# A change to a kernel

A Trainium2 kernel in Tile. Each change is traced through the code before it is run; then its result is given, and at the end why.

## The inputs

From the reference program:

~~~python
D_MODEL = 2048
BATCH = 1
SEQ = 256
DEPTH = 1
CHUNK = 64
CONV_W = 3
D_CONV = D_MODEL
N_HEADS = 16
N_KV_HEADS = 4
HEAD_DIM = 128
GROUP = N_HEADS // N_KV_HEADS
D_ATTN = N_HEADS * HEAD_DIM
D_KV = N_KV_HEADS * HEAD_DIM
IDX_HEADS = 16
IDX_DIM = 64
IDX_W_SCALE = (IDX_HEADS * IDX_DIM) ** -0.5
TOPK_MAX = 256
Q_BLOCK = 128
D_FF = 5632
ALPHA = (2.0 * DEPTH) ** 0.25
BETA = (8.0 * DEPTH) ** -0.25
LN_EPS = 1e-5
N_MOD = 6
_IN_SIZES = (D_CONV, D_CONV, D_CONV,
             D_ATTN, D_KV, D_KV,
             IDX_HEADS * IDX_DIM, IDX_DIM, IDX_HEADS,
             D_MODEL, D_MODEL)
D_IN = sum(_IN_SIZES)
kernel_name = "hybrid_shortconv_dsa_convffn_deepnorm_adaln"
_first_inputs = setup_inputs
_narrow_inputs = setup_inputs
~~~

The reference program's inputs, by name, type and shape:

~~~text
x: float32 [1, 256, 2048]
c: float32 [1, 2048]
w_cond: float32 [1, 2048, 12288]
b_cond: float32 [1, 12288]
w_in: float32 [1, 2048, 14416]
conv_a: float32 [1, 3, 2048]
idx_kn_g: float32 [1, 64]
idx_kn_b: float32 [1, 64]
w_a: float32 [1, 2048, 2048]
w_b: float32 [1, 2048, 2048]
w_o: float32 [1, 2048, 2048]
ln1_g: float32 [1, 2048]
ln1_b: float32 [1, 2048]
w_up: float32 [1, 2048, 11264]
conv_f: float32 [1, 3, 5632]
w_down: float32 [1, 5632, 2048]
ln2_g: float32 [1, 2048]
ln2_b: float32 [1, 2048]
~~~

## The kernel

This version passes the check below. Parts that the changes do not touch are left out, as marked.

~~~python
from contextlib import ExitStack
import numpy as np
import concourse.bass as bass
import concourse.tile as tile
from concourse import mybir
from concourse._compat import with_exitstack
from concourse.masks import make_identity
F32 = mybir.dt.float32
F32R = mybir.dt.float32r
AF = mybir.ActivationFunctionType
ALU = mybir.AluOpType
AX = mybir.AxisListType
P = 128
D = 2048
S = 256
KB = D // P
NT = S // P
G4 = 4
# ... lines 19 to 21 left out
HEADS, KVH, HD = 16, 4, 128
IH, IDIM = 16, 64
TOPK = 64
CHUNK = 64
EPS = 1e-5
ALPHA = 2.0 ** 0.25
LOGIT_SCALE = HD ** -0.5
IDX_SCALE = (IH * IDIM) ** -0.5
NEG = -3.0e38
# ... lines 31 to 37 stand in the diff
C_B, C_C, C_H, C_Q, C_K, C_V, C_QI, C_KI, C_GA, C_GB = (
    0, 2048, 4096, 6144, 8192, 8704, 9216, 10240, 10320, 12368)
class Step:
    def __init__(self, src, mm, after, width, cond, hold, by_hand):
        self.src, self.mm, self.after, self.width = src, mm, after, width
        self.cond, self.hold, self.by_hand = cond, hold, by_hand
        self.r = self.w = None
class Load:
    def __init__(self, src, width, use):
        self.src, self.width, self.use = src, width, use
@with_exitstack
def hybrid_block(ctx: ExitStack, tc: tile.TileContext, t, out):
    nc = tc.nc
    PSUM = bass.MemoryType.PSUM
    const = ctx.enter_context(tc.tile_pool(name="const", bufs=1))
    wts = ctx.enter_context(tc.tile_pool(name="wts", bufs=1))
    acts = ctx.enter_context(tc.tile_pool(name="acts", bufs=1))
    tmp = ctx.enter_context(tc.tile_pool(name="tmp", bufs=1))
    psum = ctx.enter_context(tc.tile_pool(name="psum", bufs=1, space=PSUM))
    stream = []
    def step(src, mm=None, after=None, width=D, cond=0.0, hold=None, by_hand=False):
        s = Step(src, mm, after, width, cond, hold, by_hand)
        stream.append(s)
        return s
    def do(f, *a):
        stream.append(lambda: f(*a))
# ... lines 64 to 69 left out
    def act(name, dt=F32):
        return acts.tile([P, G4, S], dt, tag="act", bufs=25, name=name)
    def rows_tile(name):
        return acts.tile([P, NT, 512], F32, tag="act", bufs=25, name=name)
    def bank(name):
        return psum.tile([P, 512], F32, tag="mm", bufs=5, name=name)
    def abank(name):
        return psum.tile([P, 512], F32, tag="at", bufs=3, name=name)
    def raw(src, width=D):
        r = wts.tile([P, D], F32, tag="raw", bufs=LOADS, name="raw")
        nc.sync.dma_start(r[:, :width], src)
        return r
    def upper(s, r):
        n = s.width
        hi = wts.tile([P, D], F32R, tag="hi", bufs=4, name="hi")
        nc.scalar.copy(hi[:, :n], r[:, :n])
        s.r, s.w = r, (hi,)
    def lower(s):
        n, r, (hi,) = s.width, s.r, s.w
# ... lines 89 to 99 stand in the diff
    class Split:
        def __init__(self, name):
            self.name, self.tiles = name, []
        def pair(self, b):
            if b // 2 == len(self.tiles):
                self.tiles.append(acts.tile([P, 2, 2, S], F32R, tag="act", bufs=25, name=f"{self.name}{b}"))
            return self.tiles[b // 2]
        def parts(self, b):
            x = self.pair(b)
            return x[:, b % 2, 0, :], x[:, b % 2, 1, :]
        def both(self, b):
            return self.pair(b)[:, b % 2].rearrange("p a b -> p (a b)")
    def wstat(ps, w, x, m=P):
        hi, lo = w
        for k in range(KB):
            wh, wl = hi[:, k * m:(k + 1) * m], lo[:, k * m:(k + 1) * m]
            nc.tensor.matmul(ps, wh, x.both(k), start=k == 0, stop=k == KB - 1, skip_group_check=True)
# ... lines 117 to 122 stand in the diff
        hi, lo = w
        for c in range(0, 512, cols):
            y = ps[:, c:c + cols]
            for i in range(G4):
                xh, xl = x.parts(b0 + i)
                o = i * 512 + c
                wh, wl = hi[:, o:o + cols], lo[:, o:o + cols]
                a, z = first and i == 0, last and i == G4 - 1
# ... lines 131 to 188 stand in the diff
    def later_dot():
        return dot(*later.pop(0))
    u = Split("u")
    xt = {}
    def xload(g, a=0, b=G4):
# ... lines 194 to 226 stand in the diff
    dst = qi + [kT, vt] + q + [x for pair in zip(cc, ch) for x in pair]
    assert len(dst) == NSEG
    by_token = [3, *range(8, NSEG)]
    def seg_blocks(ps, w, k, i, n, c, first, last):
        hi, lo = w
        xh, xl = u.parts(k)
        a = slice(i * n + c * P, i * n + (c + 1) * P)
        nc.tensor.matmul(ps, hi[:, a], xh, start=first, stop=False, skip_group_check=True)
        nc.tensor.matmul(ps, hi[:, a], xl, start=False, stop=False, skip_group_check=True)
        nc.tensor.matmul(ps, lo[:, a], xh, start=False, stop=last, skip_group_check=True)
    def seg_tokens(ps, w, k0, k1, n, first=True, last=True):
        hi, lo = w
        for m in range(NT):
            s = slice(m * P, (m + 1) * P)
            for k in range(k0, k1):
                xh, xl = u.parts(k)
                a = slice((k - k0) * n, (k - k0 + 1) * n)
                nc.tensor.matmul(ps[m], xh[:, s], hi[:, a], start=first and k == k0, stop=False)
                nc.tensor.matmul(ps[m], xh[:, s], lo[:, a], start=False, stop=False)
                nc.tensor.matmul(ps[m], xl[:, s], hi[:, a], start=False, stop=last and k == k1 - 1)
    def seg_unit(sg, j, w, ps):
        k0, k1, u0, _, n = SEGS[sg]
# ... lines 249 to 255 left out
    def seg_end(sg, j, ps):
        k0, _, u0, _, n = SEGS[sg]
        x = dst[u0 + j * n // 512]
        for h, p in enumerate(ps):
            if n == 256 and u0 + j * n // 512 in by_token:
                y, p = x[:, :, j % 2 * 256:(j % 2 + 1) * 256], p.rearrange("p (a b) -> p a b", a=2)
            else:
                b = h if n == 512 else j % 2
                y = flat(x)[:, b * 512:(b + 1) * 512]
            if k0 == 0:
                nc.scalar.copy(y, p)
            else:
                nc.vector.tensor_add(y, y, p)
    made = [0]
    def ahead(k):
# ... lines 271 to 344 stand in the diff
            rs = tmp.tile([P, 1], F32, tag="rs", bufs=2, name="rs")
            nc.vector.bn_stats(st, pn[:, :64])
            nc.vector.bn_aggr(mv, st)
# ... lines 348 to 485 stand in the diff
            k0, k1, u0, _, n = SEGS[sg]
            def mm(w, sg=sg, k0=k0, k1=k1, n=n, ps=ps):
                if sg == 5:
                    ps += [bank("s"), bank("s")]
                seg_tokens(ps, w, k0, k1, n, sg == 5, sg == 6)
# ... lines 491 to 499 stand in the diff
        def mm(w, ps=ps):
            ps.append(bank("cb"))
# ... lines 502 to 513 stand in the diff
            def mm(w, g=g):
                if g == 0:
# ... lines 516 to 522 stand in the diff
            if n == 0:
                sg.append(rows_tile("sg"))
# ... lines 525 to 557 stand in the diff
    st = tmp.tile([P, NT, 8, 6], F32, tag="stats", bufs=1, name="st1")
    u2 = Split("u2")
    def gate_rows():
        gm.extend(flat(x)[:, h * 512:(h + 1) * 512] for x in (act("gm"), act("gm")) for h in range(2))
        row_of(mod[:, 2, :], gm)
    def residual(c):
        v.append(rows_tile(f"v{c}"))
        xrs.append(rows_tile(f"xr{c}"))
        nc.sync.dma_start(xrs[c], t["x"][:, :, c * 512:(c + 1) * 512])
    def gated_rows(c, n, p, cols=512):
        for h in range(0, 512, cols):
            a = slice(h, h + cols)
            y = v[c][:, n, a]
            nc.vector.tensor_mul(y, gm[c][:, a], p[:, a])
            nc.vector.scalar_tensor_tensor(y, xrs[c][:, n, a], ALPHA, y, op0=ALU.mult, op1=ALU.add)
            for i in range(h, h + cols, 256):
                nc.vector.bn_stats(st[:, n, (c * 512 + i) // 256, :], v[c][:, n, i:i + 256])
    def moments(st, n):
        mv = tmp.tile([P, 2], F32, tag="mv", bufs=2, name="mv")
        rs = tmp.tile([P, 1], F32, tag="rs", bufs=2, name="rs")
        nc.vector.bn_aggr(mv, st[:, n].rearrange("p a b -> p (a b)"))
        rstd(rs, mv[:, 1:2])
        return mv[:, 0:1], rs
    def offset(mean, rs):
# ... lines 582 to 587 stand in the diff
        pm = []
        for g in range(4 if c < 3 else 1):
            def mm(w, g=g, pm=pm):
                if g == 0:
                    pm += [bank("m0"), bank("m1")]
# ... lines 593 to 599 stand in the diff
        nc.vector.tensor_mul(ab[:, 1, :], ln1[:, 1, :], mod[:, 4, :])
        nc.vector.tensor_add(ab[:, 1, :], ab[:, 1, :], mod[:, 3, :])
    do(gains)
    po = pm
    ends = [step(t["w_o"][12 + g]) for g in (1, 2, 3)]
    def normed(n, rs, off, on_act):
        for g in range(KB // G4):
# ... lines 607 to 614 left out
    def modulated2(n, g, ps):
        x = tmp.tile([P, G4, P], F32, tag="rl", bufs=3, name="u2")
        for i in range(G4):
# ... lines 618 to 622 left out
            else:
                nc.scalar.activation(x[:, i, :], ps[:, i * P:(i + 1) * P], AF.Identity,
                                     scale=ab[:, 0, k:k + 1], bias=ab[:, 1, k:k + 1])
# ... lines 626 to 628 left out
        hi, lo = w[:, :, 0, n * P:(n + 1) * P], w[:, :, 1, n * P:(n + 1) * P]
# ... lines 630 to 645 left out
        pts = [abank("zT"), abank("zT"), abank("zT"), bank("zT")]
# ... lines 647 to 686 left out
    def output(n):
# ... lines 688 to 691 left out
        for c in range(4):
            y = v[c][:, n, :]
            nc.vector.scalar_tensor_tensor(y, y, rs, ln2[c][:, 1, :], op0=ALU.mult, op1=ALU.add)
            nc.sync.dma_start(out[n * P:(n + 1) * P, c * 512:(c + 1) * 512], y)
    def channel(h, f, f0, hold):
        pa, pg, y = [], [], []
        def mm_a(w):
            pa.append(bank("ha"))
# ... lines 700 to 708 stand in the diff
            if f > 0:
                wstat(pg[0], w, u2)
                return
            hi, lo = w
            for k in range(KB):
                nc.tensor.matmul(pg[0], hi[:, k * P:(k + 1) * P], u2.both(k), start=k == 0, stop=False,
                                 skip_group_check=True)
            for k in range(KB):
                nc.tensor.matmul(pg[0][:, :S], lo[:, k * P:(k + 1) * P], u2.parts(k)[0], start=False,
# ... lines 718 to 726 stand in the diff
            stream.append(up1)
        else:
            step(t["w_up"][NFF + f], mm_g, after_g, cond=0.37, hold=hold)
    def down_rows(c, n, p, half, cols=512):
        for i in range(0, 512, cols):
            a = slice(i, i + cols)
            x = v[c][:, n, a]
            y = tmp.tile([P, 512], F32, tag="rl", bufs=3, name="yd")[:, :cols]
            nc.vector.tensor_mul(y, gf[c][:, a], p[:, a])
            if half == 0:
                nc.vector.scalar_tensor_tensor(x, x, ALPHA, y, op0=ALU.mult, op1=ALU.add)
                continue
            nc.vector.tensor_add(x, x, y)
            for j in range(i, i + cols, 256):
                nc.vector.bn_stats(st2[:, n, (c * 512 + j) // 256, :], v[c][:, n, j:j + 256])
# ... lines 742 to 749 left out
    for half, (f0, f1) in enumerate(((0, FF1), (FF1, NFF))):
# ... lines 751 to 763 left out
        ng = (f1 - f0) // G4
        for c in range(4):
            pm = []
            final = half == 1 and c == 3
            for g in range(ng - 3 if final else ng):
                def mm(w, g=g, pm=pm, h=h, ng=ng):
                    if g == 0:
                        pm += [bank("y0"), bank("y1")]
# ... lines 772 to 779 stand in the diff
                    for n in range(NT):
                        for i, s in enumerate(last):
                            xstat(pm[n], s.w, h, (ng - 3 + i) * G4, n, False, i == 2, 256 if n and i == 2 else 512)
                        if n == 0:
                            down_rows(3, 0, pm[0], 1)
                            output(0)
                    down_rows(3, 1, pm[1], 1, 256)
# ... lines 787 to 832 stand in the diff
                x()
                continue
            while len(begun) < min(used + LOADS, len(loads)):
                begin()
            used += 1
            x.use(begun[used - 1])
# ... lines 839 to 848 left out
def _layout(a):
    x, w_in = a["x"][0], a["w_in"][0]
    both = np.stack([w_in[:, C_C:C_H].reshape(D, 4, 512), w_in[:, C_H:C_Q].reshape(D, 4, 512)], 2)
    seg = np.concatenate([w_in[:, a:b] for a, b in (
        (C_QI, C_KI), (C_K, C_V), (C_V, C_QI), (C_Q, C_K))] + [both.reshape(D, 2 * D)], 1)
    return {
        "x": x.reshape(NT, P, D).transpose(1, 0, 2),
        "x_t": x.T.reshape(KB // G4, G4, P, S).transpose(0, 2, 1, 3),
# ... lines 857 to 862 stand in the diff
        **{f"w_s{i}": _segment(seg, *g) for i, g in enumerate(SEGS)},
        "conv_a": a["conv_a"][0].reshape(3, KB, P).transpose(2, 1, 0),
        "idx_gb": np.stack([a["idx_kn_g"][0], a["idx_kn_b"][0]], 1),
        "w_a": _rows(a["w_a"][0]),
        "w_b": _rows(a["w_b"][0]),
        "w_o": _rows(a["w_o"][0]),
        "ln1_cols": np.stack([a["ln1_g"][0], a["ln1_b"][0]]).reshape(2, KB, P).transpose(2, 0, 1),
# ... lines 870 to 891 left out
~~~

## The check

Each version is built for the chip and then run in the instruction-level simulator with its race detector on. The run must end, and the outputs must be finite and agree with the reference within bounds. A version can fail by a data race, a semaphore race, a deadlock, NaN or inf, wrong values, a read of memory that it has not written, or a refusal by the build. The simulator fills memory that was never written with NaN and refuses most reads of bytes that still belong to an earlier tile. Tile gives a tile its slot at its first write; tiles of one tag take their slots in the order in which the code first writes them, while other ready work may be reordered; a deadlock over slots is found when the kernel is built.

## Change 1, to the kernel above

~~~diff
--- before.py
+++ after.py
@@ -31,7 +31,7 @@
 TAKEN = -3.3e38
 OFF = -1.0e37
 NSEG = 16
-SEGS = ((0, 2, 0, 8, 512), (2, 4, 0, 8, 512), (0, 4, 8, 16, 512), (4, 8, 0, 16, 512),
+SEGS = ((0, 2, 4, 8, 512), (2, 4, 0, 8, 512), (0, 4, 8, 16, 512), (4, 8, 0, 16, 512),
         (8, 16, 0, 8, 256), (8, 12, 8, 16, 512), (12, 16, 8, 16, 512))
 AHEAD = 3
 LOADS = 4
@@ -89,11 +89,6 @@
         lo = wts.tile([P, D], F32R, tag="lo", bufs=4, name="lo")
         nc.vector.tensor_sub(lo[:, :n], r[:, :n], hi[:, :n].bitcast(F32))
         s.w = hi, lo
-    def parts(s):
-        def use(r):
-            upper(s, r)
-            lower(s)
-        return Load(s.src, s.width, use)
     def split(hi, lo, x):
         nc.scalar.copy(hi, x)
         nc.vector.tensor_sub(lo, x, hi.bitcast(F32))
@@ -117,6 +112,7 @@
             nc.tensor.matmul(ps[:, :S], wl, x.parts(k)[0], start=False, stop=k == KB - 1, skip_group_check=True)
     def total(dst, ps):
         nc.scalar.copy(dst, ps[:, S:])
+        yield 2
         nc.vector.tensor_add(dst, dst, ps[:, :S])
     def xstat(ps, w, x, b0, n, first=False, last=False, cols=512):
         s = slice(n * P, (n + 1) * P)
@@ -131,58 +127,51 @@
                 nc.tensor.matmul(y, xh[:, s], wh, start=a, stop=False, skip_group_check=True)
                 nc.tensor.matmul(y, xh[:, s], wl, start=False, stop=False, skip_group_check=True)
                 nc.tensor.matmul(y, xl[:, s], wh, start=False, stop=z, skip_group_check=True)
-    def row_of(cols, dst):
-        for g in range(4):
+    def row_of(cols, dst, g0=0):
+        for g, x in enumerate(dst, g0):
             ps = abank("row")
             for i in range(4):
                 k = 4 * g + i
                 nc.tensor.transpose(ps[:, i * P:(i + 1) * P], cols[:, k:k + 1].to_broadcast([P, P]), ident)
-            nc.scalar.copy(dst[g], ps)
+            nc.scalar.copy(x, ps)
     def flat(x):
         return x.rearrange("p a b -> p (a b)")
-    queues = {"attend": [], "conv": []}
-    def beside(queue, work, *a):
-        do(lambda: queues[queue].append(work(*a)))
-    def piece(queue):
-        while queues[queue]:
-            try:
-                next(queues[queue][0])
-                return
-            except StopIteration:
-                queues[queue].pop(0)
-    def drain(queue):
-        while queues[queue]:
-            piece(queue)
+    ends_, sides = [], []
+    def spawn(work, threads=sides):
+        threads.append([work, 1])
+    def beside(work, *a):
+        do(lambda: spawn(work(*a)))
+    def hop(phase):
+        for threads in (ends_, sides):
+            for th in list(threads):
+                if th[1] == phase:
+                    try:
+                        th[1] = next(th[0])
+                    except StopIteration:
+                        threads.remove(th)
+    def drain():
+        while ends_ or sides:
+            for phase in (1, 2, 3):
+                hop(phase)
+    const_mhalf = const.tile([P, 1], F32)
     c_col = const.tile([P, KB], F32)
-    nc.sync.dma_start(c_col, t["c"])
-    nc.scalar.activation(c_col, c_col, AF.Silu)
     ident = const.tile([P, P], F32)
-    make_identity(nc, ident)
     c_b = tmp.tile([P, D], F32, tag="row", name="c_b")
     bcond = const.tile([P, 6, KB], F32)
-    mhalf = const.tile([P, 1], F32)
-    nc.vector.memset(mhalf, -0.5)
     mod = const.tile([P, 6, KB], F32)
     half_sums = const.tile([P, 2, 2], F32)
     conv_a = const.tile([P, KB, 3], F32)
     conv_f = const.tile([P, NFF, 3], F32)
     ln1 = const.tile([P, 2, KB], F32)
     idx_gb = const.tile([P, 2, 2], F32)
-    nc.vector.memset(idx_gb, 0.0)
-    def keep_warm(n):
-        ps = abank("warm")
-        for _ in range(n):
-            nc.tensor.transpose(ps[:, :P], ident, ident)
-    def dot(p, k, halves=False):
+    mhalf = const_mhalf
+    def dot(p, k):
         def use(r):
-            for h in range(2 if halves else 1):
-                a = slice(h * 1024, (h + 1) * 1024) if halves else slice(0, D)
-                nc.vector.scalar_tensor_tensor(
-                    r[:, a], r[:, a], 1.0, c_b[:, a], op0=ALU.mult, op1=ALU.mult,
-                    accum_out=half_sums[:, p, h:h + 1] if halves else mod[:, p, k:k + 1])
+            nc.vector.scalar_tensor_tensor(
+                r, r, 1.0, c_b, op0=ALU.mult, op1=ALU.mult, accum_out=mod[:, p, k:k + 1])
             if p > 1 and k == KB - 1:
                 nc.vector.tensor_add(mod[:, p], mod[:, p], bcond[:, p])
-        return Load(t["w_cond"][p * KB + k], -D if halves else D, use)
+        return Load(t["w_cond"][p * KB + k], D, use)
     later = [(p, k) for p in (2, 3, 4, 5) for k in range(KB)]
     def conditioned(p):
         stream.append(p)
@@ -194,33 +183,29 @@
         if g not in xt:
             xt[g] = act(f"xt{g}")
         nc.sync.dma_start(xt[g][:, a:b], t["x_t"][g][:, a:b])
+    def modulate(k):
+        g, i = divmod(k, G4)
+        hi, lo = u.parts(k)
+        shift, scale = mod[:, 0, k:k + 1], mod[:, 1, k:k + 1]
+        x = xt[g][:, i, :]
+        nc.scalar.activation(hi, x, AF.Identity, scale=scale, bias=shift)
+        if k == 0:
+            nc.vector.tensor_scalar(x, x, scale, shift, op0=ALU.mult, op1=ALU.add)
+            nc.vector.tensor_sub(lo, x, hi.bitcast(F32))
+        else:
+            nc.scalar.activation(x, x, AF.Identity, scale=scale, bias=shift)
+            nc.gpsimd.tensor_sub(lo, x, hi.bitcast(F32))
     def modulated(k):
         g, i = divmod(k, G4)
-        if k == 0:
-            stream.extend([dot(0, 0, True), dot(1, 0, True)])
-        else:
-            if i == 0:
-                do(xload, g)
-            stream.extend([dot(0, k), dot(1, k)])
+        if i == 0:
+            do(xload, g)
+        stream.extend([dot(0, k), dot(1, k)])
+        do(lambda: nc.vector.tensor_add(mod[:, :2, k], mod[:, :2, k], bcond[:, :2, k]))
         def make():
-            hi, lo = u.parts(k)
-            shift, scale = mod[:, 0, k:k + 1], mod[:, 1, k:k + 1]
-            x = xt[g][:, i, :]
-            if k == 0:
-                nc.vector.tensor_scalar_add(bcond[:, 1:3], bcond[:, 1:3], 1.0)
-                nc.vector.tensor_scalar_add(bcond[:, 4:], bcond[:, 4:], 1.0)
-                nc.vector.tensor_add(half_sums[:, :, 0], half_sums[:, :, 0], bcond[:, :2, k])
-                nc.vector.tensor_add(mod[:, :2, k], half_sums[:, :, 0], half_sums[:, :, 1])
-            else:
-                nc.vector.tensor_add(mod[:, :2, k], mod[:, :2, k], bcond[:, :2, k])
-            nc.scalar.activation(hi, x, AF.Identity, scale=scale, bias=shift)
-            if k == 0:
-                nc.vector.tensor_scalar(x, x, scale, shift, op0=ALU.mult, op1=ALU.add)
-                nc.vector.tensor_sub(lo, x, hi.bitcast(F32))
-            else:
-                nc.scalar.activation(x, x, AF.Identity, scale=scale, bias=shift)
-                nc.gpsimd.tensor_sub(lo, x, hi.bitcast(F32))
-        do(make)
+            modulate(k)
+            return
+            yield
+        beside(make)
     qi, kT, q = [act(f"qi{g}") for g in range(2)], act("kT"), [act(f"q{g}") for g in range(4)]
     vt = rows_tile("v")
     cc, ch = [[rows_tile(f"{x}{g}") for g in range(4)] for x in ("cc", "ch")]
@@ -271,74 +256,135 @@
         while made[0] < k:
             modulated(made[0])
             made[0] += 1
-    def segment(sg, to, first=0, each=None, cond=0.0):
+    def segment(sg, to, each=None, cond=0.0):
         k0, k1, u0, u1, n = SEGS[sg]
         num = (u1 - u0) * 512 // n
         start = max(made[0], k1)
         ahead(k1)
-        for j in range(first, num):
+        for j in range(num):
             ps = []
             def mm(w, j=j, ps=ps):
                 ps += [bank("s") for _ in range(n // 256)]
                 seg_unit(sg, j, w, ps)
-            step(t[f"w_s{sg}"][j], mm, lambda j=j, ps=ps: seg_end(sg, j, ps), (k1 - k0) * n, cond)
+            def after(j=j, ps=ps):
+                seg_end(sg, j, ps)
+                return
+                yield
+            step(t[f"w_s{sg}"][j], mm, after, (k1 - k0) * n, cond)
             ahead(start + min(to - start, (to - start) * (j + 2) // num))
             if each:
                 each(j)
-    lead_k, lead_end, _, _, lead_n = SEGS[0]
-    lead = [Step(t["w_s0"][j], None, None, (lead_end - lead_k) * lead_n, 0.0, None, True) for j in range(2)]
     lead_ps = []
-    def lead_mm(k):
-        if k == lead_k:
-            lead_ps.extend([bank("s"), bank("s")] for _ in lead)
-        for s, ps in zip(lead, lead_ps):
-            for c in range(lead_n // P):
-                seg_blocks(ps[c // 2][:, c % 2 * S:(c % 2 + 1) * S], s.w, k, k - lead_k, lead_n, c,
-                           k == lead_k and c % 2 == 0, k == lead_end - 1)
+    def lead_mm(k, w):
+        hi, lo = w
+        for j in range(4):
+            if k == 0:
+                lead_ps.append([(bank if 2 * j + i < 5 else abank)("lead") for i in range(2)])
+            ps = lead_ps[j]
+            a = slice(j * 512, (j + 1) * 512)
+            if j in by_token:
+                seg_tokens(ps, (hi[:, a], lo[:, a]), k, k + 1, 512, k == 0, k == 1)
+                continue
+            for c in range(4):
+                seg_blocks(ps[c // 2][:, c % 2 * S:(c % 2 + 1) * S], w, k, j, 512, c,
+                           k == 0 and c % 2 == 0, k == 1)
+    def lead_split(r, w, j):
+        a = slice(j * 512, (j + 1) * 512)
+        nc.scalar.copy(w[0][:, a], r[:, a])
+        nc.vector.tensor_sub(w[1][:, a], r[:, a], w[0][:, a].bitcast(F32))
+    def first():
+        nc.sync.dma_start(c_col, t["c"])
+        nc.scalar.activation(c_col, c_col, AF.Silu)
+        make_identity(nc, ident)
+        nc.vector.memset(mhalf, -0.5)
+        nc.vector.memset(idx_gb, 0.0)
+        cond = [flat(act("cond")) for _ in range(4)]
+        for i in range(3):
+            nc.sync.dma_start(cond[i], t["w_c0"][i // 2][:, i % 2 * 1024:(i % 2 + 1) * 1024])
+        xload(0, 0, 1)
+        r = wts.tile([P, D], F32, tag="raw", bufs=LOADS, name="raw")
+        nc.sync.dma_start(r[:, :512], t["w_l"][0][:, :512])
+        nc.sync.dma_start(cond[3], t["w_c0"][1][:, 1024:])
+        nc.sync.dma_start(bcond, t["b_cond"])
+        for j in range(1, 4):
+            nc.sync.dma_start(r[:, j * 512:(j + 1) * 512], t["w_l"][0][:, j * 512:(j + 1) * 512])
+        nxt = [[flat(act("cond")) for _ in range(2)] for _ in range(2)]
+        for p in range(2):
+            for h in range(2):
+                nc.sync.dma_start(nxt[p][h], t["w_cond"][p * KB + 1][:, h * 1024:(h + 1) * 1024])
+        xload(0, 1, G4)
+        q = wts.tile([P, D], F32, tag="raw", bufs=LOADS, name="raw")
+        nc.sync.dma_start(q, t["w_l"][1])
+        ps = abank("cond")
+        for i in range(4):
+            for k in range(8 * (i % 2), 8 * (i % 2) + 8):
+                nc.tensor.matmul(ps[:, i // 2:i // 2 + 1], cond[i][:, k % 8 * P:(k % 8 + 1) * P], c_col[:, k:k + 1],
+                                 start=k == 0, stop=k == KB - 1, skip_group_check=True)
+            if i < 3:
+                for g in ((0,), (1,), (2, 3))[i]:
+                    row_of(c_col, [c_b[:, g * 512:(g + 1) * 512]], g)
+        w = [[wts.tile([P, D], F32R, tag=x, bufs=4, name=x) for x in ("hi", "lo")] for _ in range(2)]
+        nc.vector.tensor_scalar_add(bcond[:, 1:3], bcond[:, 1:3], 1.0)
+        nc.vector.tensor_scalar_add(bcond[:, 4:], bcond[:, 4:], 1.0)
+        lead_split(r, w[0], 0)
+        nc.vector.tensor_add(mod[:, :2, 0], ps[:, :2], bcond[:, :2, 0])
+        modulate(0)
+        for j in range(1, 4):
+            lead_split(r, w[0], j)
+        lead_mm(0, w[0])
+        for p in range(2):
+            for h in range(2):
+                nc.vector.scalar_tensor_tensor(
+                    nxt[p][h], nxt[p][h], 1.0, c_b[:, h * 1024:(h + 1) * 1024], op0=ALU.mult, op1=ALU.mult,
+                    accum_out=half_sums[:, p, h:h + 1])
+        nc.vector.tensor_add(half_sums[:, :, 0], half_sums[:, :, 0], bcond[:, :2, 1])
+        nc.vector.tensor_add(mod[:, :2, 1], half_sums[:, :, 0], half_sums[:, :, 1])
+        modulate(1)
+        made[0] = 2
+        for j in range(4):
+            lead_split(q, w[1], j)
+        lead_mm(1, w[1])
+    def lead_ends():
+        for j in range(4):
+            for h in range(2):
+                nc.scalar.copy(flat(dst[j])[:, h * 512:(h + 1) * 512], lead_ps[j][h])
     def constants():
         nc.sync.dma_start(conv_a, t["conv_a"])
         nc.sync.dma_start(conv_f, t["conv_f"])
         nc.sync.dma_start(ln1, t["ln1_cols"])
         for j in range(2):
             nc.sync.dma_start(idx_gb[64 * j:64 * j + 64, j, :], t["idx_gb"])
-    do(row_of, c_col, [c_b[:, g * 512:(g + 1) * 512] for g in range(4)])
-    do(keep_warm, 40)
-    do(xload, 0, 0, 1)
-    do(lambda: nc.sync.dma_start(bcond, t["b_cond"]))
-    ahead(1)
-    stream.extend(parts(s) for s in lead)
-    do(lead_mm, lead_k)
-    do(keep_warm, 20)
-    do(xload, 0, 1, G4)
-    ahead(2)
-    do(lead_mm, lead_k + 1)
-    for j in range(2):
-        do(lambda j=j: seg_end(0, j, lead_ps[j]))
-    segment(0, 4, 2)
+    do(first)
+    made[0] = 2
+    stream.extend(["split", "split"])
+    do(lead_ends)
+    segment(0, 4)
     segment(1, 5)
     do(constants)
     segment(2, 8)
     def conv3(dst, x, w):
-        nc.scalar.activation(dst, x, AF.Copy, scale=w[:, 2:3])
         for j in (1, 2):
             nc.vector.scalar_tensor_tensor(
                 dst[:, j:], x[:, :S - j], w[:, 2 - j:3 - j], dst[:, j:], op0=ALU.mult, op1=ALU.add)
     def t1k(name):
-        return tmp.tile([P, S], F32, tag="t1k", bufs=4, name=name)
+        return tmp.tile([P, S], F32, tag="t1k", bufs=5, name=name)
     off = []
     def rstd(dst, var):
         nc.vector.tensor_scalar_add(dst, var, EPS)
         nc.gpsimd.tensor_tensor(dst, dst, mhalf, op=ALU.pow)
     def indexer():
+        yield 3
         zz = tmp.tile([P, NT, 2, P], F32, tag="rl", bufs=3, name="zz")
         nc.vector.memset(zz, 0.0)
         kiT = tmp.tile([P, 2, S], F32, tag="kiT", name="kiT")
         wi = tmp.tile([P, NT, IH], F32, tag="wi", name="wi")
         ps = abank("kwT")
+        for n in range(NT):
+            nc.tensor.transpose(ps[:, n * 256:n * 256 + 80], kw[:80, n * P:(n + 1) * P], ident[:80, :80])
+        yield 1
         mvs, rss = [], []
         for n in range(NT):
             pn = ps[:, n * 256:n * 256 + 80]
-            nc.tensor.transpose(pn, kw[:80, n * P:(n + 1) * P], ident[:80, :80])
             nc.scalar.activation(wi[:, n, :], pn[:, 64:80], AF.Copy, scale=IDX_SCALE)
             st = tmp.tile([P, 6], F32, tag="st6", bufs=2, name="st")
             mv = tmp.tile([P, 2], F32, tag="mv", bufs=2, name="mv")
@@ -348,138 +394,165 @@
             rstd(rs, mv[:, 1:2])
             mvs.append(mv)
             rss.append(rs)
-        yield
+        yield 2
         for n in range(NT):
             for j in range(2):
                 nc.vector.tensor_scalar(
                     zz[:, n, j, 64 * j:64 * j + 64], ps[:, n * 256:n * 256 + 64], mvs[n][:, 0:1], rss[n],
                     op0=ALU.subtract, op1=ALU.mult)
-        yield
+        yield 1
+        yield 3
         pz = abank("kiT")
         for j in range(2):
             for n in range(NT):
                 a = slice(j * S + n * P, j * S + (n + 1) * P)
                 nc.tensor.transpose(pz[:, a], zz[:, n, j, :], ident)
+        yield 1
+        for j in range(2):
             nc.vector.tensor_scalar(
                 kiT[:, j, :], pz[:, j * S:(j + 1) * S], idx_gb[:, j, 0:1], idx_gb[:, j, 1:2],
                 op0=ALU.mult, op1=ALU.add)
-        yield
+        while not scored[0]:
+            yield 1
+        yield 3
         for n in range(NT):
             nk = (n + 1) * P
             per = 512 // nk
             sc = tmp.tile([P, S], F32, tag="sc", bufs=2, name="sc")[:, :nk]
-            for h0 in range(0, IH, per):
-                ps = abank("dots")
-                for i in range(per):
+            for h0 in range(0, IH, 2 * per):
+                pd = []
+                for h1 in (h0, h0 + per):
+                    pd.append(abank("dots"))
+                    for i in range(per):
+                        h = h1 + i
+                        nc.tensor.matmul(
+                            pd[-1][:, i * nk:(i + 1) * nk], qi[h // 8][:, h // 2 % 4, n * P:(n + 1) * P],
+                            kiT[:, h % 2, :nk], start=True, stop=True)
+                yield 1
+                rls = []
+                for ps in pd:
+                    rls.append(tmp.tile([P, 512], F32, tag="rl", bufs=3, name="rl"))
+                    nc.scalar.activation(rls[-1], ps, AF.Relu)
+                yield 2
+                for i in range(2 * per):
                     h = h0 + i
-                    nc.tensor.matmul(
-                        ps[:, i * nk:(i + 1) * nk], qi[h // 8][:, h // 2 % 4, n * P:(n + 1) * P],
-                        kiT[:, h % 2, :nk], start=True, stop=True)
-                rl = tmp.tile([P, 512], F32, tag="rl", bufs=3, name="rl")
-                nc.scalar.activation(rl, ps, AF.Relu)
-                for i in range(per):
-                    h = h0 + i
-                    r = rl[:, i * nk:(i + 1) * nk]
+                    r = rls[i // per][:, i % per * nk:(i % per + 1) * nk]
                     if h == 0:
                         nc.vector.tensor_scalar_mul(sc, r, wi[:, n, 0:1])
                     else:
                         nc.vector.scalar_tensor_tensor(
                             sc, r, wi[:, n, h:h + 1], sc, op0=ALU.mult, op1=ALU.add)
-                if h0 // per % 2:
-                    yield
+                yield 3
+            scores.append(sc)
+        for n in range(NT):
+            nk = (n + 1) * P
+            sc = scores[n]
+            yield 2
             nc.vector.memset(sc[:CHUNK, nk - CHUNK:], NEG)
             m8 = tmp.tile([P, 8], F32, tag="m8", bufs=2, name="m8")
             for i in range(TOPK // 8):
                 nc.vector.max(m8, sc)
                 nc.vector.match_replace(sc, m8, sc, TAKEN)
-                if i % (4 if n == 0 else 2) == 1:
-                    yield
+                if i % (3 if n == 0 else 2) == 1:
+                    yield 2
             nc.vector.tensor_scalar(sc, sc, TAKEN, OFF, op0=ALU.not_equal, op1=ALU.mult)
             off.append(sc)
-    o = []
-    def attend(g):
-        og = act(f"o{g}")
-        def logits(n):
-            nk = (n + 1) * P
-            per = 512 // nk
-            lg = flat(act("lg"))[:, :4 * nk].rearrange("p (a b) -> p a b", a=4)
-            for h0 in range(0, 4, per):
-                ps = abank("lg")
-                for i in range(per):
-                    nc.tensor.matmul(
-                        ps[:, i * nk:(i + 1) * nk], q[g][:, h0 + i, n * P:(n + 1) * P],
-                        kT[:, g, :nk], start=True, stop=True)
-                nc.vector.scalar_tensor_tensor(
-                    lg[:, h0:h0 + per, :], ps.rearrange("p (a b) -> p a b", a=per), LOGIT_SCALE,
-                    off[n][:, None, :].to_broadcast([P, per, nk]), op0=ALU.mult, op1=ALU.add)
-            mx = tmp.tile([P, 4], F32, tag="mx", bufs=2, name="mx")
-            nc.vector.tensor_reduce(mx, lg, axis=AX.X, op=ALU.max, negate=True)
-            sm = tmp.tile([P, 4], F32, tag="sm", bufs=2, name="sm")
+    scored, scores, o, o_done = [0], [], [], []
+    def attend(g, n):
+        nk = (n + 1) * P
+        per = 512 // nk
+        if n == 0:
+            o.append(act(f"o{g}"))
+        yield 3
+        lg = flat(act("lg"))[:, :4 * nk].rearrange("p (a b) -> p a b", a=4)
+        pl = []
+        for h0 in range(0, 4, per):
+            pl.append(abank("lg"))
+            for i in range(per):
+                nc.tensor.matmul(
+                    pl[-1][:, i * nk:(i + 1) * nk], q[g][:, h0 + i, n * P:(n + 1) * P],
+                    kT[:, g, :nk], start=True, stop=True)
+        yield 1
+        for ps, h0 in zip(pl, range(0, 4, per)):
+            nc.vector.scalar_tensor_tensor(
+                lg[:, h0:h0 + per, :], ps.rearrange("p (a b) -> p a b", a=per), LOGIT_SCALE,
+                off[n][:, None, :].to_broadcast([P, per, nk]), op0=ALU.mult, op1=ALU.add)
+        mx = tmp.tile([P, 4], F32, tag="mx", bufs=2, name="mx")
+        nc.vector.tensor_reduce(mx, lg, axis=AX.X, op=ALU.max, negate=True)
+        yield 2
+        sm = tmp.tile([P, 4], F32, tag="sm", bufs=2, name="sm")
+        for i in range(4):
+            nc.scalar.activation(lg[:, i, :], lg[:, i, :], AF.Exp, bias=mx[:, i:i + 1],
+                                 accum_out=sm[:, i:i + 1])
+        yield 1
+        nc.vector.reciprocal(sm, sm)
+        for i in range(4):
+            nc.vector.tensor_scalar_mul(lg[:, i, :], lg[:, i, :], sm[:, i:i + 1])
+        yield 3
+        pt = []
+        for k in range(n + 1):
+            pt.append(abank("pT"))
             for i in range(4):
-                nc.scalar.activation(lg[:, i, :], lg[:, i, :], AF.Exp, bias=mx[:, i:i + 1],
-                                     accum_out=sm[:, i:i + 1])
-            return lg, sm
-        def weights(lg, sm):
-            nc.vector.reciprocal(sm, sm)
-            for i in range(4):
-                nc.vector.tensor_scalar_mul(lg[:, i, :], lg[:, i, :], sm[:, i:i + 1])
-        def turned(lg, n):
-            pTs = []
-            for k in range(n + 1):
-                ps = abank("pT")
-                for i in range(4):
-                    nc.tensor.transpose(ps[:, i * P:(i + 1) * P], lg[:, i, k * P:(k + 1) * P], ident)
-                pT = tmp.tile([P, 512], F32, tag="rl", bufs=3, name="pT")
-                nc.scalar.copy(pT, ps)
-                pTs.append(pT)
-            return pTs
-        def values(pTs, n):
-            po = abank("o")
-            for k, pT in enumerate(pTs):
-                nc.tensor.matmul(po, vt[:, k, g * P:(g + 1) * P], pT, start=k == 0, stop=k == n)
-            nc.scalar.copy(og[:, :, n * P:(n + 1) * P], po.rearrange("p (a b) -> p a b", a=4))
-        a = logits(0)
-        yield
-        weights(*a)
-        b = logits(1)
-        yield
-        pTs = turned(a[0], 0)
-        weights(*b)
-        yield
-        values(pTs, 0)
-        pTs = turned(b[0], 1)
-        yield
-        values(pTs, 1)
-        o.append(og)
-        yield
+                nc.tensor.transpose(pt[-1][:, i * P:(i + 1) * P], lg[:, i, k * P:(k + 1) * P], ident)
+        yield 1
+        pTs = []
+        for ps in pt:
+            pTs.append(tmp.tile([P, 512], F32, tag="rl", bufs=3, name="pT"))
+            nc.scalar.copy(pTs[-1], ps)
+        yield 3
+        po = abank("o")
+        for k, pT in enumerate(pTs):
+            nc.tensor.matmul(po, vt[:, k, g * P:(g + 1) * P], pT, start=k == 0, stop=k == n)
+        yield 1
+        nc.scalar.copy(o[g][:, :, n * P:(n + 1) * P], po.rearrange("p (a b) -> p a b", a=4))
+        if n == NT - 1:
+            o_done.append(g)
+    def attention():
+        while len(off) < NT:
+            yield 1
+        for g in range(KVH):
+            for n in range(NT):
+                spawn(attend(g, n))
+                for _ in range(3):
+                    yield 1
     segment(3, 16)
     kws = []
     def kw_mm(w):
         kws.append(bank("kw"))
         wstat(kws[0][:80], w, u, 80)
-    kw = tmp.tile([P, S], F32, tag="kw", name="kw")
+    kw = t1k("kw")
     step(t["w_ki"], kw_mm, lambda: total(kw[:80], kws[0][:80]), KB * 80)
     def meanwhile(j):
+        if j == 0:
+            beside(indexer)
+            beside(attention)
         if j == 3:
-            beside("attend", indexer)
-            for g in range(4):
-                beside("attend", attend, g)
-    segment(4, 16, 0, meanwhile, 0.1)
+            do(lambda: ends_.append([qi_there(), 1]))
+    def qi_there():
+        scored[0] = 1
+        return
+        yield
+    segment(4, 16, meanwhile)
     cv = []
     def convolve(g):
         nc.vector.tensor_mul(flat(cc[g]), flat(cc[g]), flat(ch[g]))
         cv.append(act(f"cv{g}"))
-        yield
+        yield 1
         for h in range(2):
-            pt = abank("pz")
+            yield 3
+            pt = bank("pz")
             for i in range(2):
                 for n in range(NT):
                     c = (2 * h + i) * P
                     nc.tensor.transpose(pt[:, i * S + n * P:i * S + (n + 1) * P], cc[g][:, n, c:c + P], ident)
+            yield 1
             for i in range(2):
-                b = 4 * g + 2 * h + i
-                conv3(cv[g][:, 2 * h + i, :], pt[:, i * S:(i + 1) * S], conv_a[:, b, :])
-            yield
+                nc.scalar.activation(cv[g][:, 2 * h + i, :], pt[:, i * S:(i + 1) * S], AF.Copy,
+                                     scale=conv_a[:, 4 * g + 2 * h + i, 2:3])
+            yield 2
+            for i in range(2):
+                conv3(cv[g][:, 2 * h + i, :], pt[:, i * S:(i + 1) * S], conv_a[:, 4 * g + 2 * h + i, :])
+            yield 1
     for j in range(8, NSEG):
         ps = []
         for sg in (5, 6):
@@ -491,9 +564,11 @@
             def after(j=j, ps=ps):
                 for n in range(NT):
                     nc.vector.tensor_add(dst[j][:, n, :], dst[j][:, n, :], ps[n])
-            step(t[f"w_s{sg}"][j - u0], mm, after if sg == 6 else None, cond=0.1)
-        if j % 2:
-            beside("conv", convolve, (j - 8) // 2)
+                if j % 2:
+                    spawn(convolve((j - 8) // 2))
+                return
+                yield
+            step(t[f"w_s{sg}"][j - u0], mm, after if sg == 6 else None)
     ya = Split("ya")
     for j in range(KB):
         ps = []
@@ -502,12 +577,14 @@
             wstat(ps[0], w, u)
         def after(j=j, ps=ps):
             y, b = cv[j // 4][:, j % 4, :], t1k("b")
-            total(b, ps[0])
+            yield from total(b, ps[0])
             nc.vector.tensor_mul(y, y, b)
-            split(*ya.parts(j), y)
-        step(t["w_in"][j], mm, after, cond=0.3)
-    do(drain, "conv")
-    do(drain, "attend")
+            yield 1
+            hi, lo = ya.parts(j)
+            nc.scalar.copy(hi, y)
+            yield 2
+            nc.vector.tensor_sub(lo, y, hi.bitcast(F32))
+        step(t["w_in"][j], mm, after, cond=0.1)
     def columns(name, w, c, x, each):
         ps = []
         for g in range(4):
@@ -516,7 +593,12 @@
                     ps.extend([bank(name), bank(name)])
                 for n in range(NT):
                     xstat(ps[n], w, x, g * G4, n, g == 0, g == 3)
-            step(t[w][c * 4 + g], mm, (lambda: [each(n, ps[n]) for n in range(NT)]) if g == 3 else None, cond=0.6)
+            def after():
+                for n in range(NT):
+                    each(n, ps[n])
+                return
+                yield
+            step(t[w][c * 4 + g], mm, after if g == 3 else None, cond=0.75)
     def gated(c, x, gate, w, m):
         sg = []
         def gate_row(n, ps):
@@ -525,33 +607,47 @@
                 m.append(rows_tile("ma"))
             nc.scalar.activation(sg[0][:, n, :], ps, AF.Sigmoid)
         columns("g", "w_g", gate * 4 + c, u, gate_row)
-        columns("m", w, c, x, lambda n, ps: nc.vector.tensor_mul(m[-1][:, n, :], ps, sg[0][:, n, :]))
+        def product(n, ps):
+            nc.vector.tensor_mul(m[-1][:, n, :], ps, sg[0][:, n, :])
+            if n == NT - 1 and gate:
+                spawn(merged(c))
+        columns("m", w, c, x, product)
     ma, mb = [], []
-    for c in range(4):
-        gated(c, ya, 0, "w_a", ma)
     yb = Split("yb")
-    for k in range(KB):
-        do(lambda k=k: split(*yb.parts(k), o[k // 4][:, k % 4, :]))
+    def split_o():
+        for k in range(KB):
+            if k % 2 == 0:
+                while ready_o() <= k // 4:
+                    yield 1
+            split(*yb.parts(k), o[k // 4][:, k % 4, :])
+            if k % 2:
+                yield 2
+    def ready_o():
+        return len(o_done)
     mg = Split("mg")
     def merged(c):
         m = mb[c]
         for n in range(NT):
             nc.vector.tensor_add(m[:, n, :], m[:, n, :], ma[c][:, n, :])
-        yield
+        yield 3
+        pts = [abank("mT"), abank("mT")]
         for h in range(2):
-            pt = abank("mT")
             for i in range(2):
                 for n in range(NT):
                     b = (2 * h + i) * P
-                    nc.tensor.transpose(pt[:, i * S + n * P:i * S + (n + 1) * P], m[:, n, b:b + P], ident)
+                    nc.tensor.transpose(pts[h][:, i * S + n * P:i * S + (n + 1) * P], m[:, n, b:b + P], ident)
+        yield 1
+        for h in range(2):
             w = mg.pair(c * 4 + 2 * h)
-            pt = pt.rearrange("p (a b) -> p a b", a=2)
+            pt = pts[h].rearrange("p (a b) -> p a b", a=2)
             nc.scalar.copy(w[:, :, 0, :], pt)
             nc.vector.tensor_sub(w[:, :, 1, :], pt, w[:, :, 0, :].bitcast(F32))
-        yield
+    for c in range(4):
+        gated(c, ya, 0, "w_a", ma)
+        if c == 1:
+            beside(split_o)
     for c in range(4):
         gated(c, yb, 1, "w_b", mb)
-        beside("conv", merged, c)
     conditioned(2)
     gm, v, xrs = [], [], []
     ab = const.tile([P, 2, KB], F32)
@@ -582,6 +678,10 @@
         off = tmp.tile([P, 1], F32, tag="nmr", bufs=2, name="nmr")
         nc.vector.scalar_tensor_tensor(off, mean, -1.0, rs, op0=ALU.mult, op1=ALU.mult)
         return off
+    def rows_after(f, c, pm, *a):
+        for n in range(NT):
+            f(c, n, pm[n], *a)
+            yield 2
     do(gate_rows)
     for c in range(4):
         do(residual, c)
@@ -593,7 +693,7 @@
                 for n in range(NT):
                     xstat(pm[n], w, mg, g * G4, n, g == 0, g == 3)
             step(t["w_o"][c * 4 + g], mm,
-                 (lambda c=c, pm=pm: [gated_rows(c, n, pm[n]) for n in range(NT)]) if g == 3 else None, cond=0.3)
+                 (lambda c=c, pm=pm: rows_after(gated_rows, c, pm)) if g == 3 else None, cond=0.3)
     conditioned(4)
     def gains():
         nc.vector.tensor_mul(ab[:, 0, :], ln1[:, 0, :], mod[:, 4, :])
@@ -700,9 +800,13 @@
             wstat(pa[0], w, u2)
         def after_a():
             x = t1k("ha")
-            total(x, pa[0])
+            yield from total(x, pa[0])
+            yield 1
             y.append(t1k("hy"))
+            nc.scalar.activation(y[0], x, AF.Copy, scale=conv_f[:, f, 2:3])
+            yield 2
             conv3(y[0], x, conv_f[:, f, :])
+            yield 1
             nc.scalar.activation(y[0], y[0], AF.Gelu_apprx_tanh)
         def mm_g(w):
             pg.append(bank("hg"))
@@ -718,9 +822,15 @@
                                  stop=k == KB - 1, skip_group_check=True)
         def after_g():
             b = t1k("b")
-            total(b, pg[0])
+            yield from total(b, pg[0])
+            yield 1
+            yield 2
             nc.vector.tensor_mul(y[0], y[0], b)
-            split(*h.parts(f - f0), y[0])
+            yield 1
+            hi, lo = h.parts(f - f0)
+            nc.scalar.copy(hi, y[0])
+            yield 2
+            nc.vector.tensor_sub(lo, y[0], hi.bitcast(F32))
         step(t["w_up"][f], mm_a, after_a, cond=0.37, hold=hold if f else None)
         if f == 0:
             up1.mm, up1.after, up1.cond = mm_g, after_g, 0.0
@@ -772,8 +882,7 @@
                     for n in range(NT):
                         xstat(pm[n], w, h, g * G4, n, g == 0, g == ng - 1)
                 step(t["w_down"][c * (NFF // G4) + f0 // G4 + g], mm,
-                     (lambda c=c, pm=pm, half=half: [down_rows(c, n, pm[n], half) for n in range(NT)])
-                     if g == ng - 1 else None)
+                     (lambda c=c, pm=pm, half=half: rows_after(down_rows, c, pm, half)) if g == ng - 1 else None)
             if final:
                 last = [step(t["w_down"][c * (NFF // G4) + f0 // G4 + g]) for g in range(ng - 3, ng)]
                 def finish(pm=pm, h=h, ng=ng):
@@ -787,46 +896,50 @@
                     output(1)
                 do(finish)
     steps = [s for s in stream if isinstance(s, Step)]
-    order, passed, prepared, at, credit = [], set(), 0, 0, 0.0
+    order, passed, at, credit = [], set(), 0, 0.0
+    split_to = {upper: 0, lower: 0}
+    def split_next(part, to):
+        while split_to[part] < min(to, len(steps)):
+            x = steps[split_to[part]]
+            if x.hold and x.hold not in passed:
+                return
+            if not x.by_hand:
+                order.append(Load(x.src, x.width, lambda r, x=x: upper(x, r)) if part is upper
+                             else lambda x=x: lower(x))
+            split_to[part] += 1
     for s in stream:
-        if not isinstance(s, Step):
-            if isinstance(s, int):
-                while later and later[0][0] <= s:
+        if isinstance(s, int):
+            while later and later[0][0] <= s:
+                order.append(later_dot())
+        elif s == "split":
+            split_next(upper, split_to[upper] + 1)
+            split_next(lower, split_to[upper])
+        elif not isinstance(s, Step):
+            if isinstance(s, Load) or callable(s):
+                order.append(s)
+            else:
+                passed.add(s)
+        else:
+            at += 1
+            order.append(lambda: hop(1))
+            split_next(upper, at + AHEAD)
+            split_next(lower, min(at + AHEAD - 1, split_to[upper]))
+            if later:
+                credit += s.cond
+                if credit >= 1.0:
+                    credit -= 1.0
                     order.append(later_dot())
-            elif not isinstance(s, Load) and not callable(s):
-                passed.add(s)
-            else:
-                order.append(s)
-            continue
-        at += 1
-        while prepared < min(at + AHEAD, len(steps)):
-            x = steps[prepared]
-            if x.hold and x.hold not in passed:
-                break
-            if not x.by_hand:
-                order.append(parts(x))
-            prepared += 1
-        order.append(lambda: [piece(x) for x in queues])
-        if later:
-            credit += s.cond
-            if credit >= 1.0:
-                credit -= 1.0
-                order.append(later_dot())
-        if s.mm:
-            order.append(lambda s=s: s.mm(s.w))
-        if s.after:
-            order.append(s.after)
+            if s.mm:
+                order.append(lambda s=s: s.mm(s.w))
+            order.append(lambda: hop(2))
+            order.append(lambda: hop(3))
+            if s.after:
+                order.append(lambda s=s: spawn(s.after(), ends_))
     loads = [x for x in order if isinstance(x, Load)]
     begun, used = [], 0
     def begin():
         x = loads[len(begun)]
-        if x.width > 0:
-            begun.append(raw(x.src, x.width))
-        else:
-            r = wts.tile([P, D], F32, tag="raw", bufs=LOADS, name="raw")
-            for a in (slice(0, 1024), slice(1024, D)):
-                nc.sync.dma_start(r[:, a], x.src[:, a])
-            begun.append(r)
+        begun.append(raw(x.src, x.width))
     with tc.manual_schedule():
         for x in order:
             if not isinstance(x, Load):
@@ -857,6 +970,9 @@
         "c": a["c"].reshape(KB, P).T,
         "w_cond": a["w_cond"][0].T.reshape(6 * KB, P, D),
         "b_cond": a["b_cond"][0].reshape(6, KB, P).transpose(2, 0, 1),
+        "w_c0": np.stack([a["w_cond"][0][:, p * D:p * D + P].reshape(KB, P, P).transpose(1, 0, 2).reshape(P, D)
+                          for p in range(2)]),
+        "w_l": seg[:2 * P, :D].reshape(2, P, D),
         "w_in": _columns(w_in[:, :C_C]),
         "w_g": _rows(w_in[:, C_GA:]),
         "w_ki": w_in[:, C_KI:C_KI + 80].reshape(KB, P, 80).transpose(1, 0, 2).reshape(P, KB * 80),
~~~

### Trace

1. The diff, in order.
- `SEGS[0]` becomes `(0, 2, 4, 8, 512)`. Units 0 to 3 for k 0 and 1 move to a lead routine fed by `w_l`.
- `parts` is removed. `upper` and `lower` are now emitted separately (tags `hi`, `lo`, 4 slots each).
- `total` becomes a generator. `row_of` gains `g0`.
- The queues and `drain` calls are replaced by `ends_`, `sides`, `spawn` and `hop(1..3)`.
- `first`, `lead_mm`, `lead_split` and `lead_ends` use PSUM tags `mm` (5) and `at` (3), tag `act` (25), and `raw`.
- `t1k` goes from 4 to 5 slots, and `kw` moves into it from its own tag.
- The indexer, attention, convolve and the step ends become phased generators.
- `yb` is split by `split_o`, spawned after `c == 1` of the `ya` loop. `merged` is spawned from `product`.
- Row ends, channel ends and the emission loop are rewritten. `w_c0` and `w_l` are added to the layout.

2. Lead units. `dst` is qi0, qi1, kT, vt, q0..q3. `seg[:2 * P, :D]` holds 2048 columns: 1024 of QI, 512 of K, 512 of V, which are units 0 to 3. `SEGS[0]` now covers units 4 to 7 with `num` = 4. All eight units get their k 0..1 product, so the changed constant is consistent.

3. PSUM in the lead. `(bank if 2 * j + i < 5 else abank)` gives indices 0..4 to `mm` and 5..7 to `at`, which is eight banks. Does the `cond` bank block an `at` slot? Its last reader, `tensor_add(mod[:, :2, 0], ps[:, :2], ...)`, is emitted before `lead_mm(0, w[0])`, and the row banks are copied out earlier. It closes. For c%2 == 1 the matmul has `start` false and finds bits cleared by c%2 == 0, so it overwrites, as the Trainium skill's PSUM page states for a cleared bit. Both halves then add at k = 1.

4. The condition product. Column 0 is finished (i = 0, 1) before column 1 starts (i = 2). The second start clears the bank's bits but not its data, by the same page, so column 0 survives. `w_c0` is [input partition, k, output channel] and contracts with `c_col[:, k]`, giving channels 0..127. bcond is loaded, and 1.0 is added to its scale rows, before the read. It closes.

5. Space. `t1k` grows by one [P, 256] F32 tile, 1 KiB, and the old `kw` tag gives 1 KiB back. The sum does not move.

6. Hop timing. The steps of `segment(4, ...)` are numbered 0 to 15. The kw end is spawned after the preceding step: its copy comes at hop 1 and its add at hop 2 of step 0. The indexer is spawned after step 0 and transposes kw at hop 3 of step 1, so kw is written. The end of j = 3 stands in `ends_` ahead of `qi_there`, and `ends_` is walked before `sides`, so at step 4 qi is complete before `scored[0] = 1` is seen. Dots run to step 10. Top-k resumes at hop 2 of steps 11 to 14 for n = 0 and then to about step 19 for n = 1, when `len(off)` is 2.

7. Attention. The first spawn is near step 20, and one follows every three steps, eight in all, so the last is near step 41. Each thread takes five steps from the next one, so `o_done` has four entries near step 46. Overlap in `at`: a thread's `po` in its fourth step meets the next thread's logits, at most 1 + 2 = 3 banks. That fits.

8. Is `yb` complete when read, now that the drains are gone? The j = 8..15 loop is steps 16 to 31 and `w_in` is 32 to 47. Each `gated` is 4 + 4 = 8 steps, so `ya` takes 48 to 79, and `yb` is first read at 84. `beside(split_o)` stands after c = 1, that is after step 63. Attention ended about 17 steps earlier, so `split_o` never waits and does two k per resumption: hop 1 and hop 2 of step 64, then hop 2 of 65, 66 and so on to k = 15 at step 70. The data is ready in time, provided the slots exist.

9. Slots of `act` during the earlier overlap. At step 44: u 8, vt 1, o 4, lg 1, cv 2, ya 6 = 22. At step 48: u 8, o 4, cv 1, ya 8 = 21. Both are under 25.

10. Slots of `act` from step 64. Who is live?
- `u`: 8 tiles. `columns("g", "w_g", gate * 4 + c, u, gate_row)` with gate 1 reads them from step 80 on.
- `ya`: 8 tiles, read by `columns("m", w, c, x, product)` for c = 2 (68 to 71) and c = 3 (76 to 79).
- `o`: 4 tiles, read by `split_o` itself.
- `ma`: 2 tiles, the second written at hop 1 of step 64; `merged` needs both later.

The sum is 22. The `Split` tiles, `act` and `rows_tile` all carry `tag="act", bufs=25`.

11. `split_o` by hand. Step 64: yb0 makes 23, yb1 makes 24, and o0 is finished after k = 3, leaving 23. Steps 65 and 66: yb2 24, yb3 25, o1 goes, 24. Step 67: k 8 and 9 write yb4, 25. Step 68, hop 1: the end of c = 2's gate columns writes a new `sg`, the 26th. Even without it, k = 10 at hop 2 writes yb5, the 26th, with o2 still needed for k = 11. By step 79 u, ya and yb alone ask for 24, and at least three `ma` come on top, 27.

12. Could a slot come free later and only delay the write? `sg` is written by `nc.scalar.activation(sg[0][:, n, :], ps, AF.Sigmoid)`. The earliest `ya` release needs the matmuls of step 79. Those need weights from `nc.scalar.copy(hi[:, :n], r[:, :n])`, which for the steps beyond the look-ahead of 3 are emitted after this activation. `u` frees later still, and o2 and o3 free only through later `split_o` instructions, whose `nc.scalar.copy(hi, x)` stands in the same queue. That is a cycle.

13. Does the old order explain why 25 sufficed? There the `yb` split came after all four `ya` passes: u 8 + ma 4 + o 4 = 16, growing by a net 4, with ya already gone. The early spawn removed that release.

14. Other places: `merged` takes two `at` banks after attention has ended. Channel ends yield between writes and reads in emission order. Makes spawned by `modulated` run at the next step's first hop, before their matmuls. The left-out lines touch none of the counted tiles.

15. Weighing: the lead, the indexer and the attention handover close. The `act` demand of 26 at step 68 against 25 slots, with every release emitted later behind the blocked engine, is certain on this manual order. The forecast is a slot deadlock found when the kernel is built.

Verdict before the run: it deadlocks (chance of passing: 5 in 100).

### Result

The version deadlocked.

~~~text
DeadlockException: Deadlock detected!
Tile sg_5310 (needed by I-5312, InstActivation from kernel.py::608) is waiting for a slot of tag 'act' of pool 'acts' (bufs=25); all of that tag's slots are held by ma_4749, ma_5017, o2_3763, o3_4126, u0_204, u10_1387, u12_1618, u14_1775, u2_394, u4_745, u6_975, u8_1158, ya0_3819, ya10_4403, ya12_4516, ya14_4608, ya2_3940, ya4_4058, ya6_4178, ya8_4288, yb0_5153, yb2_5193, yb4_5231, yb6_5266, yb8_5305.
Tile raw_5354 (needed by I-5355, InstDMACopy from kernel.py::80) is waiting for a slot of tag 'raw' (without tag= or offset=, a tile's tag is its name) of pool 'wts' (bufs=4); all of that tag's slots are held by raw_5236, raw_5277, raw_5314, raw_5320.
If the tiles on a line above must be live at the same time, raise bufs= for their tag or give some of them another tag.
  line 1005, in kernel: nc = build({n: v.shape for n, v in arrays.items()})
  line 999, in build: with tile.TileContext(nc, schedule_with_timeline_sim=True) as tc:
~~~

## Trying a fix

Steps 10 to 12 found this. The message's `act` holders are 8 `u`, 8 `ya`, 5 `yb`, 2 `ma`, `o2` and `o3`, 25 in all, and `sg_5310` is the 26th. The repair here keeps `split_o` from writing before `ya` drains; the `raw` line follows from the stall.

~~~diff
--- before.py
+++ after.py
@@ -645,5 +645,5 @@
     for c in range(4):
         gated(c, ya, 0, "w_a", ma)
-        if c == 1:
+        if c == 3:
             beside(split_o)
     for c in range(4):
~~~

`split_o` starts at step 80, after every `ya` matmul is emitted. Before that `act` peaks at 24: u 8, ya 8, o 4, ma 3, sg 1. Later counts also reach 24. Blocks 0 to 3 are split at step 80, 8 to 11 by step 84 and 12 to 15 by step 86; their reads come at 84, 86 and 87. The main risk is a second fault in the rewritten later phases, which the deadlock may have hidden. Chance of passing: 80 in 100.

The patched version passed the check.

The passing run confirms the later start of `split_o`, within the check; the patched version was not run on a chip. The patch cures the fault and gives up the overlap with the third `ya` pass, in which steps 64 to 70 would have done the split. The forecast's "Before that `act` peaks at 24" is false for the whole program: in `segment(3, 16)`, 16 `dst`, 8 `u` and `xt3` make 25, which still fits.

## Why change 1 failed

The rule comes from the code and the message: `Split`, `act` and `rows_tile` tiles share `tag="act", bufs=25`, and a tile needs a free slot at its first write. A full tag only delays that write if some release can come without waiting, through data or a queue, for the blocked instruction. Before the change, the `yb` splits were emitted after all four `gated(c, ya, 0, ...)` passes, so every read of `ya` was emitted before `yb`'s first write, and none had to wait behind it.

On a chip. The build stops while the instructions are being ordered, so no program exists and nothing reaches a chip.

The trace in hindsight. Steps 10 to 12 decided it, and step 11's count holds. Step 12 is false in "The earliest `ya` release needs the matmuls of step 79": the fourth pass's first column step, 76, is the last reader of blocks 0 to 3, so ya0 and ya2 could go after it. Step 76 still lies behind the blocked activation, so the cycle stands. The result agrees with step 8's claim that `split_o` does not wait, as far as k = 9: o0 and o1 are gone and yb8 is already written when `sg` blocks. The deadlock alone did not settle the lead banks, the indexer timing or the attention handover; the patched version keeps them and passed, so no second fault showed.

To carry over. When a change moves a producer earlier among tiles that share one tag, count every live tile of that tag at each new first write, and check that some release can come without waiting, through data or a queue, for the blocked instruction.
